# A change to a kernel

A Trainium2 kernel in Tile. Each change is traced through the code before it is run; then its result is given, and at the end why.

## The inputs

From the reference program:

~~~python
D_MODEL = 1024
BATCH = 1
SEQ = 256
DEPTH = 2
EPS = 1e-6
CHUNK = 128
RET_HEADS = 4
RET_DK = 256
RET_DV = 512
RET_QK = RET_HEADS * RET_DK
RET_V = RET_HEADS * RET_DV
ROPE_BASE = 10000.0
SSD_INNER = 2 * D_MODEL
SSD_HEADDIM = 64
SSD_HEADS = SSD_INNER // SSD_HEADDIM
SSD_GROUPS = 4
SSD_HPG = SSD_HEADS // SSD_GROUPS
SSD_STATE = 128
SSD_CONV = 4
SSD_BC = SSD_GROUPS * SSD_STATE
SSD_CONV_CH = SSD_INNER + 2 * SSD_BC
D_FF = -(-8 * D_MODEL // (3 * 256)) * 256
IN_SIZES = (RET_QK, RET_QK, RET_V, RET_V, SSD_INNER, SSD_CONV_CH, SSD_HEADS, D_MODEL, D_MODEL)
D_IN = sum(IN_SIZES)
kernel_name = "hybrid_retention_ssd_gated_block"
_drawn_inputs = setup_inputs
def setup_inputs(seed: int = 0) -> dict:
    key = jax.random.key(seed)
    ks = jax.random.split(key, 20)
    f32 = jnp.float32
    def nrm(k, shape, fan_in):
        return jax.random.normal(k, shape, f32) * (fan_in ** -0.5)
    def gain(k, shape):
        return 1.0 + 0.02 * jax.random.normal(k, shape, f32)
    dt0 = jnp.exp(jax.random.uniform(ks[6], (DEPTH, SSD_HEADS), f32, math.log(1e-3), math.log(1e-1)))
    dt_bias = dt0 + jnp.log(-jnp.expm1(-dt0))
    a_log = jnp.log(jax.random.uniform(ks[7], (DEPTH, SSD_HEADS), f32, 1.0, 16.0))
    return {
        "x": jax.random.normal(ks[0], (BATCH, SEQ, D_MODEL), f32),
        "norm_mix_w": gain(ks[1], (DEPTH, D_MODEL)),
        "w_in": nrm(ks[2], (DEPTH, D_MODEL, D_IN), D_MODEL),
        "ret_out": nrm(ks[3], (DEPTH, RET_V, D_MODEL), RET_V),
        "conv_w": nrm(ks[4], (DEPTH, SSD_CONV, SSD_CONV_CH), SSD_CONV),
        "conv_b": 0.02 * jax.random.normal(ks[5], (DEPTH, SSD_CONV_CH), f32),
        "dt_bias": dt_bias,
        "a_log": a_log,
        "d_skip": gain(ks[8], (DEPTH, SSD_HEADS)),
        "ssd_norm_w": gain(ks[9], (DEPTH, SSD_INNER)),
        "ssd_out": nrm(ks[10], (DEPTH, SSD_INNER, D_MODEL), SSD_INNER),
        "w_o": nrm(ks[11], (DEPTH, D_MODEL, D_MODEL), D_MODEL),
        "norm_ffn_w": gain(ks[12], (DEPTH, D_MODEL)),
        "w_gate_up": nrm(ks[13], (DEPTH, D_MODEL, 2 * D_FF), D_MODEL),
        "w_down": nrm(ks[14], (DEPTH, D_FF, D_MODEL), D_FF),
        "final_norm_w": gain(ks[15], (D_MODEL,)),
    }
def setup_inputs(seed=0):
    import zlib
    import numpy as np
    out = dict(_drawn_inputs(seed))
    spreads = {}
    factors = {'conv_b': 2.757,
     'd_skip': 6.259,
     'ssd_norm_w': 3.775,
     'norm_ffn_w': 2.963,
     'final_norm_w': 2.86}
    for name, (base, spread) in spreads.items():
        noise = np.random.default_rng([zlib.crc32(name.encode()), seed]).standard_normal(out[name].shape)
        drawn = base * np.exp(spread * noise) if base else spread * noise
        out[name] = __import__('jax').numpy.asarray(drawn.astype(out[name].dtype))
    for name, factor in factors.items():
        out[name] = (out[name] * factor).astype(out[name].dtype)
    return out
~~~

## The kernel

This version passes the check below. Parts that the changes do not touch are left out, as marked.

~~~python
import math
from contextlib import ExitStack
from heapq import heappop, heappush
import concourse.bass as bass
import concourse.tile as tile
from concourse import mybir
from concourse._compat import with_exitstack
F32 = mybir.dt.float32
F32R = mybir.dt.float32r
AF = mybir.ActivationFunctionType
ALU = mybir.AluOpType
PSUM = bass.MemoryType.PSUM
DRAM = bass.MemoryType.DRAM
P = 128
D = 1024
SEQ = 256
NT = 2
DEPTH = 2
EPS = 1e-6
RH, DK, DV = 4, 256, 512
SG, HPG, HD = 4, 8, 64
NH = SG * HPG
M2 = NT * NH
FF = 2816
NPAIR = FF // 512
C_Q, C_K, C_V, C_G, C_Z, C_X, C_DT, C_GR, C_GS = 0, 1024, 2048, 4096, 6144, 8192, 11264, 11296, 12320
NB = 24
K_ID, K_GT, K_LE, K_COS, K_SIN, K_DEC = 0, 128, 256, 640, 896, 1152
K_N = K_DEC + RH * SEQ
class Op:
    def __init__(self, eng, cost, fn, pr, table=None):
        self.eng, self.cost, self.fn, self.pr, self.table = eng, cost, fn, pr, table
class Event:
    def __init__(self):
        self.src, self.waiters, self.value = None, [], None
class Sem:
    def __init__(self, n):
        self.free, self.waiters = [(0.0, None)] * n, []
class Stream:
    def __init__(self, gen):
        self.gen, self.value, self.eng, self.after = gen, None, None, []
class Flow:
    TABLE = 1283.0
    HOP = {
        "pe": {"pe": 0.0, "act": 197.0, "dve": 197.0, "pool": 197.0, "sp": 100.0},
        "act": {"pe": 271.0, "act": 153.0, "dve": 142.0, "pool": 170.0, "sp": 100.0},
        "dve": {"pe": 256.0, "act": 128.0, "dve": 127.0, "pool": 155.0, "sp": 100.0},
        "pool": {"pe": 200.0, "act": 75.0, "dve": 74.0, "pool": 75.0, "sp": 100.0},
        "sp": {"pe": 0.0, "act": 0.0, "dve": 0.0, "pool": 0.0, "sp": 0.0},
    }
    def __init__(self):
        self.now, self.seq, self.live = 0.0, 0, 0
        self.events, self.ready = [], {}
        self.busy, self.table, self.cur = set(), None, None
        self.dma_free = 0.0
    def _push(self, t, what, arg):
        self.seq += 1
        heappush(self.events, (t, self.seq, what, arg))
    def _mark(self):
        return (self.now, self.cur.eng if self.cur else None)
    def spawn(self, gen):
        self.live += 1
        p = Stream(gen)
        if self.cur:
            p.eng = self.cur.eng
            p.after = [self._mark()]
        self._push(self.now, "go", p)
    def transfer(self, nbytes):
        start = max(self.now + 650.0, self.dma_free)
        self.dma_free = start + nbytes / 360.0
        return self.dma_free + 1200.0 - self.now
    def set(self, ev, value=None):
        ev.src, ev.value = self._mark(), value
        for p in ev.waiters:
            p.value = value
            p.after.append(ev.src)
            self._push(self.now, "go", p)
        ev.waiters = []
    def release(self, sem):
        if sem.waiters:
            p = sem.waiters.pop(0)
            p.after.append(self._mark())
            self._push(self.now, "go", p)
        else:
            sem.free.append(self._mark())
    def _step(self, p):
# ... lines 87 to 94 left out
        self.cur = None
        if isinstance(req, Op):
            t = max([self.now] + [a + self.HOP[e][req.eng] for a, e in p.after if e])
            p.after = []
            self._push(t, "ready", (req, p))
        elif isinstance(req, Event):
            if req.src:
                p.value = req.value
                p.after.append(req.src)
                self._push(self.now, "go", p)
            else:
                req.waiters.append(p)
        elif isinstance(req, Sem):
            if req.free:
                p.after.append(req.free.pop(0))
                self._push(self.now, "go", p)
            else:
                req.waiters.append(p)
        else:
            p.after = []
            self._push(self.now + req, "go", p)
    def run(self):
        while self.events:
            self.now = self.events[0][0]
            while self.events and self.events[0][0] <= self.now:
# ... lines 120 to 122 left out
                elif what == "ready":
                    self.ready.setdefault(arg[0].eng, []).append((seq, *arg))
                else:
                    self.busy.discard(arg)
            for eng, ops in self.ready.items():
                if not ops or eng in self.busy:
                    continue
                best = min(ops, key=lambda o: (o[1].pr + self._loads(o[1]), o[0]))
                ops.remove(best)
                _, op, p = best
# ... lines 133 to 137 left out
                p.after.append((self.now + cost, eng))
                self.busy.add(eng)
                self._push(self.now + cost, "free", eng)
                self._push(self.now + cost, "go", p)
        assert not self.live, f"{self.live} streams never ended"
    def _loads(self, op):
        return float(op.table is not None and self.table is not None and op.table != self.table)
TABLES = {AF.Exp: "exp", AF.Silu: "silu", AF.Sigmoid: "sigmoid"}
# ... lines 146 to 150 left out
    ssd_out, w_o, norm_ffn_w, w_gate_up, w_down, final_norm_w, consts, out,
):
    nc = tc.nc
    HB, RB, TAIL, WARM = 6, 4, 5, 2
    cp = ctx.enter_context(tc.tile_pool(name="cp", bufs=1))
    wp = ctx.enter_context(tc.tile_pool(name="wp", bufs=HB))
    big = ctx.enter_context(tc.tile_pool(name="big", bufs=4))
    tp = ctx.enter_context(tc.tile_pool(name="tp", bufs=2))
    sp = ctx.enter_context(tc.tile_pool(name="sp", bufs=2))
    accp = ctx.enter_context(tc.tile_pool(name="accp", bufs=4, space=PSUM))
    trp = ctx.enter_context(tc.tile_pool(name="trp", bufs=2, space=PSUM))
    smp = ctx.enter_context(tc.tile_pool(name="smp", bufs=2, space=PSUM))
    drp = ctx.enter_context(tc.tile_pool(name="drp", bufs=2, space=DRAM))
    fl = Flow()
    def act(n, pr, out, in_, func, psum=False, **kw):
        ptr = sum(hasattr(kw.get(a), "shape") for a in ("scale", "bias"))
        cost = 0.833 * n + (50 if psum else 92) + 93 * ptr + (95 if "accum_out" in kw else 0)
        return Op("act", cost, lambda: nc.scalar.activation(out=out, in_=in_, func=func, **kw),
                  pr, TABLES.get(func))
    def dve(n, pr, fn):
        return Op("dve", 1.04 * n + 69, fn, pr)
    def tt(n, pr, out, in0, in1, op):
        return dve(n, pr, lambda: nc.vector.tensor_tensor(out=out, in0=in0, in1=in1, op=op))
    def stt(n, pr, out, in0, scalar, in1, op0, op1):
        return Op("dve", 1.04 * n + 130, lambda: nc.vector.scalar_tensor_tensor(
            out=out, in0=in0, scalar=scalar, in1=in1, op0=op0, op1=op1), pr)
    def ts(n, pr, out, in0, s1, s2, op0, op1=None):
        kw = {} if op1 is None else {"op1": op1}
        return Op("dve", 0.52 * n + 70, lambda: nc.vector.tensor_scalar(
            out=out, in0=in0, scalar1=s1, scalar2=s2, op0=op0, **kw), pr)
    def pool(n, pr, out, in0, in1, op):
        cost = 470 if op == ALU.pow else 2.09 * n + 155
        return Op("pool", cost, lambda: nc.gpsimd.tensor_tensor(out=out, in0=in0, in1=in1, op=op), pr)
    def pe(cost, pr, fn):
        return Op("pe", cost, fn, pr)
    def mm_cost(n, fp32=False):
        return max(n * (4 if fp32 else 1) / 2.4 + 2.5, 109)
    def pooled(pool_, shape, dt, tag, bufs):
        sem = Sem(bufs)
        return sem, lambda name=tag: pool_.tile(list(shape), dt, tag=tag, name=name, bufs=bufs)
    accS, new_acc = pooled(accp, (P, 512), F32, "acc", 4)
    trS, new_tr = pooled(trp, (P, 512), F32, "tr", 2)
    smS, new_sm = pooled(smp, (P, 512), F32, "sm", 2)
    rawS, new_raw = pooled(wp, (P, D), F32, "raw", RB)
    hlS = Sem(HB)
    caS, new_ca = pooled(tp, (P, 2, SEQ), F32, "ca", 2)
    cbS, new_cb = pooled(tp, (P, 2, SEQ), F32, "cb", 2)
    silS, new_sil = pooled(tp, (P, 512), F32, "sil", 3)
    sxS, new_sx = pooled(tp, (P, 512), F32, "sx", 4)
    segS, new_seg = pooled(tp, (P, HPG, P), F32, "seg", 2)
    wbS, new_wb = pooled(tp, (P, D), F32, "wb", 1)
    prS, cbmS = Sem(1), Sem(2)
    bigS = {k: Sem(4) for k in ("A", "C", "D", "Y", "xT")}
    def new_big(tag, dt, shape=(P, 4, SEQ)):
        return big.tile(list(shape), dt, tag=tag, name=tag)
    h = [cp.tile([P, D], F32, tag=f"h{t}", name=f"h{t}") for t in range(NT)]
    cst = cp.tile([P, K_N], F32, tag="cst", name="cst")
    ident = cst[:, K_ID : K_ID + P]
    gt = cst[:, K_GT : K_GT + P]
    le = cst[:, K_LE : K_LE + P]
    ones = cst[:, K_LE + P : K_LE + 2 * P]
    cos = cst[:, K_COS : K_COS + SEQ]
    sin = cst[:, K_SIN : K_SIN + SEQ]
    mhalf = cp.tile([P, 2], F32, tag="mhalf", name="mhalf")
    jobs = []
    specs = []
    def add_job(srcs):
        evs = []
        for src, k, n in srcs:
            ev = Event()
            evs.append(ev)
            specs.append((src, k, n, ev, len(jobs)))
        jobs.append(evs)
    def rows(w, k0, k, n0, n):
        return (w[k0 : k0 + k * P, n0 : n0 + n].rearrange("(k p) n -> p k n", p=P), k, n)
    def tm_srcs(w, n0, n=512, kper=2):
        return [rows(w, k0, kper, n0, n) for k0 in range(0, D, kper * P)]
    def fm_srcs(w, n0):
        return [rows(w, k0, 4, n0, 256) for k0 in range(0, D, 4 * P)]
    def out_srcs(w):
        return [rows(w, k0, 1, 0, D) for k0 in range(0, w.shape[0], P)]
    first_pieces, rest_pieces = Event(), Event()
    def feeder():
        for i, (src, k, n, ev, job) in enumerate(specs):
            if i == 4:
                fl.set(first_pieces)
                yield rest_pieces
            yield rawS
            def load():
                raw = new_raw()
                nc.sync.dma_start(out=raw[:, : k * n].rearrange("p (k n) -> p k n", k=k), in_=src)
                return raw
            raw = yield Op("sp", 450, load, job)
            fl.spawn(splitter(raw, k, n, ev, job, fl.transfer(512 * k * n)))
    def splitter(raw, k, n, ev, job, landed):
        yield landed
        yield hlS
        m = k * n
        pr = job - 0.7
        def split_h():
            wh = wp.tile([P, D], F32R, tag="wh", name="wh")
            nc.scalar.activation(out=wh[:, :m], in_=raw[:, :m], func=AF.Copy)
            return wh
        wh = yield Op("act", 0.833 * m + 92, split_h, pr)
        def split_l():
            wl = wp.tile([P, D], F32R, tag="wl", name="wl")
            nc.vector.tensor_tensor(out=wl[:, :m], in0=raw[:, :m], in1=wh[:, :m].bitcast(F32), op=ALU.subtract)
            return wl
        wl = yield Op("dve", 1.04 * m + 69, split_l, pr)
        fl.release(rawS)
        fl.set(ev, (wh[:, :m].rearrange("p (k n) -> p k n", k=k), wl[:, :m].rearrange("p (k n) -> p k n", k=k)))
    def mm3(ps, lh, ll, rh, rl, first, last):
        nc.tensor.matmul(ps, lhsT=lh, rhs=rh, start=first, stop=False)
        nc.tensor.matmul(ps, lhsT=lh, rhs=rl, start=False, stop=False)
        nc.tensor.matmul(ps, lhsT=ll, rhs=rh, start=False, stop=last)
    class Operand:
        def __init__(self, n, tags):
            self.n, self.tags = n, tags
            self.parts = [None] * n
            self.ready = [[Event() for _ in range(NT)] for _ in range(n)]
        def take(self, i):
            tag = self.tags[i]
            if self.parts[i] is None:
                self.parts[i] = Event()
                yield bigS[tag]
                yield bigS[tag]
                fl.set(self.parts[i], (new_big(tag, F32R), new_big(tag, F32R)))
            else:
                yield self.parts[i]
        def at(self, i):
            return self.parts[i].value
        def drop(self, i):
            fl.release(bigS[self.tags[i]])
            fl.release(bigS[self.tags[i]])
    def transposed(src, n, dst, i, t, pr):
        yield from dst.take(i)
        yield trS
        def emit():
            ps = new_tr()
            for j in range(n):
                nc.tensor.transpose(out=ps[:, j * P : (j + 1) * P], in_=src[:, j * P : (j + 1) * P], identity=ident)
            return ps[:, : n * P].rearrange("p (j t) -> p j t", j=n)
        v = yield pe(110 * n, pr, emit)
        dh, dl = (a[:, :n, t * P : (t + 1) * P] for a in dst.at(i))
        yield act(n * P, pr, dh, v, AF.Copy, psum=True)
        yield tt(n * P, pr, dl, v, dh.bitcast(F32), ALU.subtract)
        fl.release(trS)
        fl.set(dst.ready[i][t])
    def power(ms, n, pr, tag, bufs):
        r = sp.tile([P, 2], F32, tag=tag, name=tag, bufs=bufs)
        yield pool(n, pr, r[:, :n], ms[:, :n], mhalf[:, :n], ALU.pow)
        return r
    def small2(tag, bufs=6):
        return sp.tile([P, 2], F32, tag=tag, name=tag, bufs=bufs)
    def load_wb(src, pr):
        yield wbS
        def emit():
            w = new_wb()
            nc.gpsimd.dma_start(out=w, in_=src.partition_broadcast(P))
            return w
        w = yield Op("pool", 1050, emit, pr)
        yield 4000.0
        return w
    class Norm:
        def __init__(self, w):
            self.xT = Operand(2, ["xT", "xT"])
            self.w, self.wb, self.left = w, [Event(), Event()], 4
            self.rstd = [Event() for _ in range(NT)]
            self.ss = [None, None]
        def start(self, pr):
            wb = yield from load_wb(self.w, pr)
            for e in self.wb:
                fl.set(e, wb)
        def half(self, t, n, pr):
            nsl = slice(n * 512, (n + 1) * 512)
            fl.spawn(self.square(t, n, pr))
            wb = yield self.wb[n]
            yield silS
            xn = new_sil()
            yield tt(512, pr, xn, h[t][:, nsl], wb[:, nsl], ALU.mult)
            self.left -= 1
            if not self.left:
                fl.release(wbS)
            yield from transposed(xn, 4, self.xT, n, t, pr)
            fl.release(silS)
        def square(self, t, n, pr):
# ... lines 337 to 341 left out
            junk = new_sil()
            yield act(512, pr + (0.5 if pr < 0 else 0.05), junk, h[t][:, nsl], AF.Square, scale=1.0 / 32.0, accum_out=ss[:, n : n + 1])
            fl.release(silS)
            if n == 0:
# ... lines 346 to 348 left out
            ms = small2("ms")
            yield ts(1, pr, ms[:, :1], ss[:, 0:1], ss[:, 1:2], EPS, ALU.add, ALU.add)
            r = yield from power(ms, 1, pr, "rstd", 6)
            fl.set(self.rstd[t], r[:, :1])
    at_job = [0]
    def tm_job(xT, post, n=512, kper=2, token_outer=False):
# ... lines 355 to 358 left out
        if not token_outer:
            order.sort(key=lambda tk: tk[1])
        acc = [None] * NT
        for t, k in order:
# ... lines 363 to 367 left out
            def emit():
                if k == 0:
                    acc[t] = new_acc()
                xh, xl = xT.at(k // 4)
                mm3(acc[t][:, :n], xh[:, k % 4, tsl], xl[:, k % 4, tsl], wh[:, k % kper, :], wl[:, k % kper, :], k == 0, k == 7)
# ... lines 373 to 375 left out
            if k == 7:
                fl.spawn(post(t, acc[t], j))
    def fm_job(xT, post):
        j = at_job[0]
# ... lines 380 to 382 left out
        ps = None
        for b in range(2):
            fsl = slice(b * P, (b + 1) * P)
            for k in range(8):
# ... lines 387 to 389 left out
                def emit():
                    a = new_acc() if ps is None else ps
                    xh, xl = xT.at(k // 4)
                    mm3(a[:, b * SEQ : (b + 1) * SEQ], wh[:, k % 4, fsl], wl[:, k % 4, fsl],
                        xh[:, k % 4, :], xl[:, k % 4, :], k == 0, k == 7)
                    return a
                ps = yield pe(3 * mm_cost(256), j + 0.5, emit)
                if b == 1 and k % 4 == 3:
                    fl.release(hlS)
        fl.spawn(post(ps, j))
    def out_job(op, nk, post, head=0):
        j = at_job[0]
# ... lines 402 to 409 left out
            def emit():
                if acc[t][n] is None:
                    acc[t][n] = new_acc()
                gh, gl = op.at(k // 4)
                tsl = slice(t * P, (t + 1) * P)
                nsl = slice(n * 512, (n + 1) * 512)
                mm3(acc[t][n], gh[:, k % 4, tsl], gl[:, k % 4, tsl], wh[:, 0, nsl], wl[:, 0, nsl], k == 0, k == nk - 1)
# ... lines 417 to 430 left out
        for t in range(NT):
            for n in range(2):
                for k in range(nk - TAIL, nk):
                    yield from part(t, n, k)
                    if t == 1 and n == 1:
                        fl.release(hlS)
                        if k % 4 == 3 or k == nk - 1:
                            op.drop(k // 4)
                fl.spawn(post(t, n, acc[t][n], j))
    def add_layer_jobs(l):
        for c in range(4):
            add_job(tm_srcs(w_in[l], C_V + 512 * c, kper=1 if l == c == 0 else 2))
        for c in range(3):
            add_job(tm_srcs(w_in[l], C_DT + 352 * c, 352))
# ... lines 445 to 464 left out
    def params(l, done):
        cvr = sp.tile([P, P], F32, tag="cvr", name="cvr", bufs=1)
        prm = sp.tile([P, 3, NH], F32, tag="prm", name="prm", bufs=1)
        def emit():
            nc.gpsimd.dma_start(out=cvr[0:96, :], in_=conv_w[l].rearrange("i (b c) -> (i b) c", c=P))
            nc.gpsimd.dma_start(out=cvr[96:120, :], in_=conv_b[l].rearrange("(b c) -> b c", c=P))
            for i, s in enumerate((dt_bias, a_log, d_skip)):
                nc.gpsimd.dma_start(out=prm[:, i, :], in_=s[l].partition_broadcast(P))
        yield 9000.0
        yield Op("pool", 5200, emit, 0)
        yield 3000.0
        yield smS
        def tr():
            ps = new_sm()
            nc.tensor.transpose(out=ps[:, :120], in_=cvr[:120, :], identity=ident[:120, :120])
            return ps
        ps = yield pe(110, 0, tr)
        cv = sp.tile([P, 5, NB], F32, tag="cv", name="cv", bufs=1)
        yield dve(120, 0, lambda: nc.vector.tensor_copy(out=cv.rearrange("p i b -> p (i b)"), in_=ps[:, :120]))
        fl.release(smS)
        fl.set(done, (cv, prm))
    def layer(l, mix, nxt):
        xT = mix.xT
        par = Event()
        fl.spawn(params(l, par))
        v_ev = [[Event() for _ in range(NT)] for _ in range(RH)]
        v_t = [None] * RH
        def v_post(c):
            def post(t, ps, j):
                if t == 0:
                    v_t[c] = Event()
                    yield bigS["A"]
                    yield bigS["Y"]
                    fl.set(v_t[c], (new_big("A", F32R, (P, NT, DV)), new_big("Y", F32R, (P, NT, DV))))
                vh, vl = yield v_t[c]
                r = yield mix.rstd[t]
                yield act(512, j, vh[:, t, :], ps, AF.Identity, psum=True, scale=r)
                yield stt(512, j, vl[:, t, :], ps, r, vh[:, t, :].bitcast(F32), ALU.mult, ALU.subtract)
                fl.release(accS)
                fl.set(v_ev[c][t])
            return post
        for c in range(RH):
            first = l == c == 0
            yield from tm_job(xT, v_post(c), kper=1 if first else 2, token_outer=l > 0 and c == 0)
        rr_ev = Event()
        def token_rows():
# ... lines 511 to 514 left out
            dg = tp.tile([P, P], F32, tag="ca", name="dg", bufs=2)
            for t in range(NT):
                r = yield mix.rstd[t]
                yield ts(P, pr, dg, ident, r, None, ALU.mult)
                def emit():
                    if not box:
                        box.append(new_sm())
                    nc.tensor.matmul(box[0][:, t * P : (t + 1) * P], lhsT=ones, rhs=dg, start=True, stop=True)
                yield pe(mm_cost(P, True), pr, emit)
            fl.release(caS)
            rr = tp.tile([P, 3, SEQ], F32, tag="rr", name="rr", bufs=1)
            ps = box[0][:, :SEQ]
            yield dve(256, pr, lambda: nc.vector.tensor_copy(out=rr[:, 0, :], in_=ps))
            yield tt(256, pr, rr[:, 1, :], cos, ps, ALU.mult)
            yield tt(256, pr, rr[:, 2, :], sin, ps, ALU.mult)
            fl.release(smS)
            fl.set(rr_ev, rr)
        fl.spawn(token_rows())
        dps = sp.tile([P, M2], F32, tag="dps", name="dps", bufs=1)
        dt_ev = [Event() for _ in range(NT)]
        sgr, sgr_ev = [None] * NT, [[Event() for _ in range(3)] for _ in range(NT)]
        def gr_post(c):
            def post(t, ps, j):
                r = yield mix.rstd[t]
                lo = NH if c == 0 else 0
                if lo:
                    _, prm = yield par
                    yield stt(NH, j, dps[:, t * NH : (t + 1) * NH], ps[:, :NH], r, prm[:, 0, :], ALU.mult, ALU.add)
                    fl.set(dt_ev[t])
                    yield bigS["D"]
                    sgr[t] = new_big("D", F32, (P, D))
                o = 352 * c + lo - NH
                yield act(352 - lo, j, sgr[t][:, o : o + 352 - lo], ps[:, lo:352], AF.Sigmoid, psum=True, scale=r)
                fl.release(accS)
                fl.set(sgr_ev[t][c])
            return post
        steps_ev = Event()
        def small(tag):
            return sp.tile([P, M2], F32, tag=tag, name=tag, bufs=1)
        def v3(a):
            return a.rearrange("p (t h) -> p t h", t=NT)
        def steps():
            pr = at_job[0] + 1
            _, prm = yield par
            ea = sp.tile([P, NH], F32, tag="ea", name="ea", bufs=1)
            yield dt_ev[0]
            yield dt_ev[1]
            ax, sr, pol, dtt, la = small("ax"), small("sr"), small("pol"), small("dtt"), small("la")
            n = M2
            yield stt(n, pr, ax, dps, -1.0, dps, ALU.mult, ALU.max)
            yield act(n, pr, ax, ax, AF.Exp, scale=-1.0)
            yield act(NH, pr, ea, prm[:, 1, :], AF.Exp)
            yield ts(n, pr, sr, ax, 2.0, None, ALU.add)
            yield dve(6 * n, pr, lambda: nc.vector.reciprocal(out=sr, in_=sr))
            yield tt(n, pr, sr, ax, sr, ALU.mult)
            yield tt(n, pr, ax, sr, sr, ALU.mult)
            cf = [2.0 / (2 * i + 1) for i in range(9)]
            yield ts(n, pr, pol, ax, cf[8], cf[7], ALU.mult, ALU.add)
            for i in range(6, -1, -1):
                yield tt(n, pr, pol, pol, ax, ALU.mult)
                yield ts(n, pr, pol, pol, cf[i], None, ALU.add)
            yield tt(n, pr, pol, pol, sr, ALU.mult)
            yield stt(n, pr, dtt, dps, 0.0, pol, ALU.max, ALU.add)
            yield stt(n, pr, v3(la), v3(dtt), -1.0, ea.unsqueeze(1).broadcast_to([P, NT, NH]), ALU.mult, ALU.mult)
            yield 1200.0
            yield smS
            def sums():
                ps = new_sm()
                nc.tensor.matmul(ps[:, :M2], lhsT=le, rhs=la, start=True, stop=True)
                nc.tensor.matmul(ps[:, M2 : M2 + NH], lhsT=gt, rhs=la[:, :NH], start=True, stop=True)
                return ps
            ps = yield pe(240, pr, sums)
            acs, dec = small("acs"), small("dec")
            yield dve(n, pr, lambda: nc.vector.tensor_copy(out=acs, in_=ps[:, :M2]))
            yield act(n, pr, dec, ps[:, NH : M2 + NH], AF.Exp, psum=True)
            fl.release(smS)
            yield smS
            def sums_t():
                ps = new_sm()
                for t in range(NT):
                    nc.tensor.matmul(ps[:NH, t * P : (t + 1) * P], lhsT=la[:, t * NH : (t + 1) * NH], rhs=le,
                                     start=True, stop=True)
                return ps
            ps = yield pe(430, pr, sums_t)
            acsT = sp.tile([NH, NT, P], F32, tag="acsT", name="acsT", bufs=1)
            yield act(SEQ, pr, acsT, ps[:NH, :SEQ].rearrange("p (t i) -> p t i", t=NT), AF.Copy, psum=True)
            fl.release(smS)
            def out_dma():
                dr = drp.tile([NT, NH, P], F32, tag="acs", name="acs")
                nc.sync.dma_start(out=dr.rearrange("t h i -> h t i"), in_=acsT)
                return dr
            dr = yield Op("sp", 100, out_dma, pr)
            yield 2500.0
            fl.set(steps_ev, (dtt, acs, dec, dr))
        for c in range(3):
            if c == 1:
                fl.spawn(steps())
            yield from tm_job(xT, gr_post(c), 352)
        ret_ev = [Event() for _ in range(RH)]
        def rotary(dst, done):
            def post(ps, j):
                rr = yield rr_ev
                pv = ps.rearrange("p (b t) -> p b t", b=2)
                d = yield dst
                yield caS
                yield cbS
                tcx, tsx = new_ca(), new_cb()
                yield tt(512, j, tcx, pv, rr[:, 1, :].unsqueeze(1).broadcast_to([P, 2, SEQ]), ALU.mult)
                yield tt(512, j, tsx, pv, rr[:, 2, :].unsqueeze(1).broadcast_to([P, 2, SEQ]), ALU.mult)
                fl.release(accS)
                yield pool(SEQ, j, d[:, 0, :], tcx[:, 0, :], tsx[:, 1, :], ALU.subtract)
                yield pool(SEQ, j, d[:, 1, :], tsx[:, 0, :], tcx[:, 1, :], ALU.add)
                fl.release(caS)
                fl.release(cbS)
                fl.set(done)
            return post
        def retention(hd, dst, q_ev, k_ev):
            pr = at_job[0]
            yield q_ev
            yield k_ev
            q, k = dst.value[:, 0:2, :], dst.value[:, 2:4, :]
            yield smS
            def scores():
                ps = new_sm()
                for b in range(2):
                    nc.tensor.matmul(ps[:, :SEQ], lhsT=k[:, b, :P], rhs=q[:, b, :], start=b == 0, stop=b == 1)
                for b in range(2):
                    nc.tensor.matmul(ps[:, SEQ : SEQ + P], lhsT=k[:, b, P:], rhs=q[:, b, P:], start=b == 0, stop=b == 1)
                return ps
            ps = yield pe(1290, pr, scores)
            fl.release(bigS["C"])
            yield prS
            yield caS
            yield cbS
            prb = tp.tile([P, 3 * P], F32, tag="pr", name="pr", bufs=1)
            ph = tp.tile([P, 3 * P], F32R, tag="ca", name="ph", bufs=2)
            pl = tp.tile([P, 3 * P], F32R, tag="cb", name="pl", bufs=2)
            dec = cst[:, K_DEC + hd * SEQ : K_DEC + (hd + 1) * SEQ]
            yield tt(SEQ, pr, prb[:, :SEQ], ps[:, :SEQ], dec, ALU.mult)
            yield tt(P, pr, prb[:, SEQ:], ps[:, SEQ : SEQ + P], dec[:, :P], ALU.mult)
            fl.release(smS)
            yield act(3 * P, pr, ph, prb, AF.Copy)
            yield tt(3 * P, pr, pl, prb, ph.bitcast(F32), ALU.subtract)
            for t in range(NT):
                yield v_ev[hd][t]
            vh, vl = v_t[hd].value
            yield smS
            yield smS
            def mix0():
                y = new_sm("y0")
                mm3(y, ph[:, :P], pl[:, :P], vh[:, 0, :], vl[:, 0, :], True, True)
                return y
            def mix1():
                y = new_sm("y1")
                mm3(y, ph[:, P : 2 * P], pl[:, P : 2 * P], vh[:, 0, :], vl[:, 0, :], True, False)
                mm3(y, ph[:, 2 * P :], pl[:, 2 * P :], vh[:, 1, :], vl[:, 1, :], False, True)
                return y
# ... lines 672 to 680 left out
            for t, y in enumerate((y0, y1)):
                yield act(512, pr, yt[:, t, :], y, AF.Square, psum=True, accum_out=ss[:, t : t + 1])
                yield act(512, pr, yt[:, t, :], y, AF.Copy, psum=True)
                fl.release(smS)
            ms = small2("ms")
            yield ts(2, pr, ms, ss, 1.0 / DV, EPS, ALU.mult, ALU.add)
            r = yield from power(ms, 2, pr, "rr2", 6)
            fl.set(ret_ev[hd], (yt, r))
        for hd in range(RH):
            dst, q_ev, k_ev = Event(), Event(), Event()
            def slot(dst):
                yield bigS["C"]
                fl.set(dst, new_big("C", F32))
            fl.spawn(slot(dst))
            yield from fm_job(xT, rotary_half(rotary, dst, 0, q_ev))
            yield from fm_job(xT, rotary_half(rotary, dst, 1, k_ev))
            fl.spawn(retention(hd, dst, q_ev, k_ev))
        def conv(ps, blk, dst, pr):
            cv, _ = yield par
# ... lines 700 to 703 left out
            u, cvt = new_ca(), new_cb()
            yield tt(512, pr, u, pv, rr[:, 0, :].unsqueeze(1).broadcast_to([P, 2, SEQ]), ALU.mult)
            fl.release(accS)
            def col(i, b):
                return cv[:, i, blk + b : blk + b + 1]
            def first():
                for b in range(2):
                    nc.scalar.activation(out=cvt[:, b, :], in_=u[:, b, :], func=AF.Identity, scale=col(3, b), bias=col(4, b))
            def tap(s):
                for b in range(2):
                    nc.vector.scalar_tensor_tensor(out=cvt[:, b, s:], in0=u[:, b, : SEQ - s], scalar=col(3 - s, b),
                                                   in1=cvt[:, b, s:], op0=ALU.mult, op1=ALU.add)
            yield Op("act", 980, first, pr)
            for s in range(1, 4):
                yield Op("dve", 790, lambda: tap(s), pr)
            yield act(512, pr, dst, cvt, AF.Silu)
            fl.release(caS)
            fl.release(cbS)
        bc = [Event(), Event()]
        bc_ev = [[Event(), Event()] for _ in range(2)]
        def bc_post(w, jj):
            def post(ps, j):
                if jj == 0:
                    yield bigS["D"]
                    fl.set(bc[w], new_big("D", F32))
                d = yield bc[w]
                yield from conv(ps, 16 + 4 * w + 2 * jj, d[:, 2 * jj : 2 * jj + 2, :], j)
                fl.set(bc_ev[w][jj])
            return post
        for w in range(2):
            for jj in range(2):
                yield from fm_job(xT, bc_post(w, jj))
        xs_t = [Event() for _ in range(SG)]
        xs_ev = [[Event(), Event()] for _ in range(SG)]
        ys_ev = [Event() for _ in range(SG)]
        cb_left = [SG]
        def xs_post(g, jj):
            def post(ps, j):
                if jj == 0:
                    yield bigS["C"]
                    fl.set(xs_t[g], new_big("C", F32, (P, NT, 512)))
                xs = yield xs_t[g]
                yield sxS
                sT = new_sx("sT").rearrange("p (b t) -> p b t", b=2)
                yield from conv(ps, 4 * g + 2 * jj, sT, j)
                yield trS
                def emit():
                    tps = new_tr()
                    for t in range(NT):
                        for b in range(2):
                            nc.tensor.transpose(out=tps[:, (2 * t + b) * P : (2 * t + b + 1) * P],
                                                in_=sT[:, b, t * P : (t + 1) * P], identity=ident)
                    return tps
                tps = yield pe(440, j, emit)
                yield act(512, j, xs[:, :, jj * 256 : (jj + 1) * 256], tps.rearrange("p (t c) -> p t c", t=NT),
                          AF.Copy, psum=True)
                fl.release(sxS)
                fl.release(trS)
                fl.set(xs_ev[g][jj])
            return post
        def hb(col, o, g):
            return col[:, o + g * HPG : o + (g + 1) * HPG].unsqueeze(2).broadcast_to([P, HPG, HD])
        def h3(a):
            return a.rearrange("p (h d) -> p h d", d=HD)
        def ssd_group(g):
            pr = at_job[0]
            lp = j_g + g
            dtt, acs, dec, dr = yield steps_ev
            _, prm = yield par
            for w in range(2):
                yield bc_ev[w][g // 2]
            bT, cT = bc[0].value, bc[1].value
            yield cbmS
            yield smS
            def scores():
                ps = new_sm("cps")
                nc.tensor.matmul(ps[:, :SEQ], lhsT=bT[:, g, :P], rhs=cT[:, g, :], start=True, stop=True)
                nc.tensor.matmul(ps[:, SEQ : SEQ + P], lhsT=bT[:, g, P:], rhs=cT[:, g, P:], start=True, stop=True)
                return ps
            ps = yield pe(650, pr, scores)
            cb = sp.tile([P, 3, P], F32, tag="cbm", name="cbm")
            yield tt(3 * P, lp, cb, ps[:, : 3 * P].rearrange("p (b i) -> p b i", b=3),
                     cst[:, K_LE : K_LE + 3 * P].rearrange("p (b i) -> p b i", b=3), ALU.mult)
            fl.release(smS)
            cb_left[0] -= 1
            if not cb_left[0]:
                fl.release(bigS["D"])
                fl.release(bigS["D"])
            for e in xs_ev[g]:
                yield e
            xs = xs_t[g].value
            x0_ev = Event()
            for t in range(NT):
                fl.spawn(ssd_chunk(g, t, lp, pr, dtt, acs, dec, dr, prm, cb, xs, x0_ev))
        def ssd_chunk(g, t, lp, pr, dtt, acs, dec, dr, prm, cb, xs, x0_ev):
            yield segS
            def bring():
                sg = new_seg()
                nc.sync.dma_start(out=sg, in_=dr[t, g * HPG : (g + 1) * HPG, :].partition_broadcast(P))
                return sg
            sg = yield Op("sp", 1500, bring, lp)
            yield 2500.0
            c0 = t * NH + g * HPG
            yield Op("pool", 1860, lambda: nc.gpsimd.tensor_tensor(
                out=sg, in0=sg, in1=acs[:, c0 : c0 + HPG].unsqueeze(2).broadcast_to([P, HPG, P]), op=ALU.subtract), lp)
            yield Op("pool", 2730, lambda: nc.gpsimd.tensor_scalar(
                out=sg, in0=sg, scalar1=0.0, scalar2=None, op0=ALU.min), lp)
            yield act(1024, lp, sg, sg, AF.Exp)
            yield tt(1024, lp, sg, sg, cb[:, 2 * t, :].unsqueeze(1).broadcast_to([P, HPG, P]), ALU.mult)
            yield sxS
            xdt = new_sx("xdt")
            yield tt(512, lp, h3(xdt), h3(xs[:, t, :]), hb(dtt, t * NH, g), ALU.mult)
            yield sxS
            tail = new_sx("tail")
            dsb = prm[:, 2, g * HPG : (g + 1) * HPG].unsqueeze(2).broadcast_to([P, HPG, HD])
            yield pool(512, lp, h3(tail), h3(xs[:, t, :]), dsb, ALU.mult)
            if t == 1:
                x0 = yield x0_ev
                yield smS
                def inter():
                    ps = new_sm("ips")
                    nc.tensor.matmul(ps, lhsT=cb[:, 1, :], rhs=x0, start=True, stop=True)
                    return ps
                ips = yield pe(856, pr, inter)
                yield tt(512, lp, h3(x0), h3(ips), hb(dec, 0, g), ALU.mult)
                fl.release(smS)
                yield pool(512, lp, tail, tail, x0, ALU.add)
                fl.release(sxS)
            yield smS
            def intra():
                ps = new_sm("yps")
                for i in range(HPG):
                    nc.tensor.matmul(ps[:, i * HD : (i + 1) * HD], lhsT=sg[:, i, :], rhs=xdt[:, i * HD : (i + 1) * HD],
                                     start=True, stop=True)
                return ps
            yps = yield pe(870, pr, intra)
            fl.release(segS)
            yield tt(512, lp, xs[:, t, :], yps, tail, ALU.add)
            fl.release(smS)
            fl.release(sxS)
            if t == 0:
                yield tt(512, lp, h3(xdt), h3(xdt), hb(dec, NH, g), ALU.mult)
                fl.set(x0_ev, xdt)
            else:
                fl.release(sxS)
                fl.release(cbmS)
                fl.set(ys_ev[g])
        j_g = at_job[0] + 2 * SG
        for g in range(SG):
            for jj in range(2):
                yield from fm_job(xT, xs_post(g, jj))
            fl.spawn(ssd_group(g))
        yr = Operand(RH, ["Y", "Y", "A", "A"])
        def g_post(hd):
            def post(t, ps, j):
                r = yield mix.rstd[t]
                yield silS
                sil = new_sil()
                yield act(512, j, sil, ps, AF.Silu, psum=True, scale=r)
                fl.release(accS)
                yt, rs = yield ret_ev[hd]
                yield stt(512, j, sil, yt[:, t, :], rs[:, t : t + 1], sil, ALU.mult, ALU.mult)
                if t == 1:
                    fl.release(bigS["A"])
                yield from transposed(sil, 4, yr, hd, t, j)
                fl.release(silS)
# ... lines 870 to 873 left out
        def ret_post(t, n, ps, j):
            nsl = slice(n * 512, (n + 1) * 512)
            for e in sgr_ev[t]:
                yield e
            yield tt(512, j, sgr[t][:, nsl], ps, sgr[t][:, nsl], ALU.mult)
            fl.release(accS)
            fl.set(mr_ev[t][n])
# ... lines 881 to 884 left out
        def ssd_w(i):
            w = yield from load_wb(ssd_norm_w[l][i * D : (i + 1) * D], at_job[0])
            fl.set(wbs[i], w)
        for i in range(2):
            fl.spawn(ssd_w(i))
        def z_post(g):
            def post(t, ps, j):
                r = yield mix.rstd[t]
                yield silS
                sil = new_sil()
                yield act(512, j, sil, ps, AF.Silu, psum=True, scale=r)
                fl.release(accS)
                yield ys_ev[g]
                y = xs_t[g].value[:, t, :]
                yield tt(512, j, sil, sil, y, ALU.mult)
                ss, ms = small2("ss"), small2("ms")
                yield act(512, j, y, sil, AF.Square, accum_out=ss[:, :1])
                if t == 1:
                    fl.release(bigS["C"])
                yield ts(1, j, ms[:, :1], ss[:, :1], 1.0 / 512, EPS, ALU.mult, ALU.add)
                rz = yield from power(ms, 1, j, "rz", 6)
                w = yield wbs[g // 2]
# ... lines 907 to 916 left out
        def gs_post(c):
            def post(t, ps, j):
                r = yield mix.rstd[t]
                if c == 0:
                    yield bigS["D"]
                    sgs[t] = new_big("D", F32, (P, D))
                yield act(512, j, sgs[t][:, c * 512 : (c + 1) * 512], ps, AF.Sigmoid, psum=True, scale=r)
                fl.release(accS)
                fl.set(sgs_ev[t][c])
            return post
# ... lines 927 to 931 left out
        ffn = Norm(norm_ffn_w[l])
        fl.spawn(ffn.start(at_job[0]))
        def ssd_post(t, n, ps, j):
            nsl = slice(n * 512, (n + 1) * 512)
            yield sgs_ev[t][n]
            yield tt(512, j - 1, sgs[t][:, nsl], ps, sgs[t][:, nsl], ALU.mult)
            fl.release(accS)
            yield mr_ev[t][n]
            yield tt(512, j - 1, sgr[t][:, nsl], sgr[t][:, nsl], sgs[t][:, nsl], ALU.add)
            yield from transposed(sgr[t][:, nsl], 4, mT, n, t, j - 1)
            if n == 1:
                fl.release(bigS["D"])
                fl.release(bigS["D"])
        yield from out_job(yz, 16, ssd_post)
        def add_to(norm):
            def post(t, n, ps, j):
                nsl = slice(n * 512, (n + 1) * 512)
                yield tt(512, j - 1, h[t][:, nsl], h[t][:, nsl], ps, ALU.add)
                fl.release(accS)
                yield from norm.half(t, n, j - 1)
            return post
        yield from out_job(mT, 8, add_to(ffn), head=8 - TAIL)
        gu = Operand(NPAIR + 1, ["A", "C", "Y", "A", "C", "Y"])
        for c in range(NPAIR + 1):
            n = 512 if c < NPAIR else FF - 512 * NPAIR
            kper = 2 if c < NPAIR else 4
            sg_ev = [Event() for _ in range(NT)]
            def gate_post(n, sg_ev):
                def post(t, ps, j):
                    r = yield ffn.rstd[t]
                    yield silS
                    s = new_sil()
                    yield act(n, j, s[:, :n], ps[:, :n], AF.Silu, psum=True, scale=r)
                    fl.release(accS)
                    fl.set(sg_ev[t], s)
                return post
            def up_post(n, sg_ev, c):
                def post(t, ps, j):
                    s = yield sg_ev[t]
                    r = yield ffn.rstd[t]
                    yield stt(n, j, s[:, :n], ps[:, :n], r, s[:, :n], ALU.mult, ALU.mult)
                    fl.release(accS)
                    yield from transposed(s, n // P, gu, c, t, j)
                    fl.release(silS)
                return post
            yield from tm_job(ffn.xT, gate_post(n, sg_ev), n, kper, token_outer=c == 0)
            yield from tm_job(ffn.xT, up_post(n, sg_ev, c), n, kper)
        for i in range(2):
            ffn.xT.drop(i)
        fl.spawn(nxt.start(at_job[0]))
        yield from out_job(gu, FF // P, add_to(nxt))
    def rotary_half(rotary, dst, which, done):
        part = Event()
        def give():
            d = yield dst
            fl.set(part, d[:, 2 * which : 2 * which + 2, :])
        fl.spawn(give())
        return rotary(part, done)
    class Final(Norm):
        def half(self, t, n, pr):
            nsl = slice(n * 512, (n + 1) * 512)
            fl.spawn(self.square(t, n, pr))
            wb = yield self.wb[n]
            yield silS
            hw = new_sil()
            yield tt(512, pr, hw, h[t][:, nsl], wb[:, nsl], ALU.mult)
            r = yield self.rstd[t]
            if n == 0:
                yield ts(512, pr, hw, hw, r, None, ALU.mult)
            else:
                yield act(512, pr, hw, hw, AF.Identity, scale=r)
            yield Op("sp", 100, lambda: nc.sync.dma_start(out=out[0, t * P : (t + 1) * P, nsl], in_=hw), pr)
            fl.release(silS)
    for l in range(DEPTH):
        add_layer_jobs(l)
    def whole():
# ... lines 1008 to 1010 left out
        junk = cp.tile([P, 2], F32, tag="junk", name="junk")
        def fills():
            nc.vector.memset(mhalf, -0.5)
            nc.vector.memset(zeros, 0.0)
        def load(dst, src):
            return Op("sp", 450, lambda: nc.sync.dma_start(out=dst, in_=src), -1)
        def x_half(t, n):
            nsl = slice(n * 512, (n + 1) * 512)
            yield load(h[t][:, nsl], x[0, t * P : (t + 1) * P, nsl])
            fl.spawn(arrived(t, n, fl.transfer(4 * P * 512)))
        def arrived(t, n, ns):
            yield ns
            yield from norms[0].half(t, n, -1)
        def warm():
            yield Op("act", 1400, lambda: nc.scalar.activation(out=junk, in_=mhalf, func=AF.Copy), -2)
        def warm_pe():
            yield smS
            def emit():
                ps = new_sm("idle")
                for _ in range(WARM):
                    nc.tensor.matmul(ps, lhsT=zeros[:, :P], rhs=zeros, start=True, stop=True)
            yield pe(WARM * 1700, -2, emit)
            fl.release(smS)
            fl.release(sxS)
        def w_half(n):
            nsl = slice(n * 512, (n + 1) * 512)
            yield load(first_wb[:, nsl], norm_mix_w[0][nsl].partition_broadcast(P))
            fl.spawn(w_arrived(n, fl.transfer(4 * P * 512)))
        def w_arrived(n, ns):
            yield ns
            fl.set(norms[0].wb[n], first_wb)
# ... lines 1042 to 1060 left out
    def rest_of_consts():
        yield 9000.0
        yield Op("sp", 450, lambda: nc.sync.dma_start(out=cst[:, K_ID + P :], in_=consts[:, K_ID + P :]), -1)
# ... lines 1064 to 1087 left out
_INS = ["x", "norm_mix_w", "w_in", "ret_out", "conv_w", "conv_b", "dt_bias", "a_log", "d_skip", "ssd_norm_w",
        "ssd_out", "w_o", "norm_ffn_w", "w_gate_up", "w_down", "final_norm_w"]
def kernel(**inputs):
# ... lines 1091 to 1097 left out
    for name in _INS:
        a = _np.ascontiguousarray(inputs[name])
        arrays[f"in_{name}_dram"] = a
        args.append(nc.dram_tensor(f"in_{name}_dram", a.shape, _mybir.dt.from_np(a.dtype), kind="ExternalInput").ap())
    a = _constants(_np)
    arrays["consts_dram"] = a
    args.append(nc.dram_tensor("consts_dram", a.shape, _mybir.dt.from_np(a.dtype), kind="ExternalInput").ap())
    args.append(nc.dram_tensor("out_0_dram", (1, SEQ, D), F32, kind="ExternalOutput").ap())
# ... lines 1106 to 1110 left out
~~~

## The check

Each version is built for the chip and then run in the instruction-level simulator with its race detector on. The run must end, and the outputs must be finite and agree with the reference within bounds. A version can fail by a data race, a semaphore race, a deadlock, NaN or inf, wrong values, a read of memory that it has not written, or a refusal by the build. The simulator fills memory that was never written with NaN and refuses most reads of bytes that still belong to an earlier tile. Tile gives a tile its slot at its first write; tiles of one tag take their slots in the order in which the code first writes them, while other ready work may be reordered; a deadlock over slots is found when the kernel is built.

## Change 1, to the kernel above

~~~diff
--- before.py
+++ after.py
@@ -184,7 +184,7 @@
     def pe(cost, pr, fn):
         return Op("pe", cost, fn, pr)
     def mm_cost(n, fp32=False):
-        return max(n * (4 if fp32 else 1) / 2.4 + 2.5, 109)
+        return n * 4 / 2.4 + 4 if fp32 else max(n / 2.4 + 13.4, 110)
     def pooled(pool_, shape, dt, tag, bufs):
         sem = Sem(bufs)
         return sem, lambda name=tag: pool_.tile(list(shape), dt, tag=tag, name=name, bufs=bufs)
@@ -622,8 +622,8 @@
                 yield tt(512, j, tcx, pv, rr[:, 1, :].unsqueeze(1).broadcast_to([P, 2, SEQ]), ALU.mult)
                 yield tt(512, j, tsx, pv, rr[:, 2, :].unsqueeze(1).broadcast_to([P, 2, SEQ]), ALU.mult)
                 fl.release(accS)
-                yield pool(SEQ, j, d[:, 0, :], tcx[:, 0, :], tsx[:, 1, :], ALU.subtract)
-                yield pool(SEQ, j, d[:, 1, :], tsx[:, 0, :], tcx[:, 1, :], ALU.add)
+                yield tt(SEQ, j, d[:, 0, :], tcx[:, 0, :], tsx[:, 1, :], ALU.subtract)
+                yield tt(SEQ, j, d[:, 1, :], tsx[:, 0, :], tcx[:, 1, :], ALU.add)
                 fl.release(caS)
                 fl.release(cbS)
                 fl.set(done)
@@ -804,11 +804,12 @@
             sg = yield Op("sp", 1500, bring, lp)
             yield 2500.0
             c0 = t * NH + g * HPG
-            yield Op("pool", 1860, lambda: nc.gpsimd.tensor_tensor(
-                out=sg, in0=sg, in1=acs[:, c0 : c0 + HPG].unsqueeze(2).broadcast_to([P, HPG, P]), op=ALU.subtract), lp)
-            yield Op("pool", 2730, lambda: nc.gpsimd.tensor_scalar(
-                out=sg, in0=sg, scalar1=0.0, scalar2=None, op0=ALU.min), lp)
-            yield act(1024, lp, sg, sg, AF.Exp)
+            def differences():
+                for i in range(HPG):
+                    nc.scalar.activation(out=sg[:, i, :], in_=sg[:, i, :], func=AF.Relu, scale=-1.0,
+                                         bias=acs[:, c0 + i : c0 + i + 1])
+            yield Op("act", HPG * (0.833 * P + 185), differences, lp)
+            yield act(1024, lp, sg, sg, AF.Exp, scale=-1.0)
             yield tt(1024, lp, sg, sg, cb[:, 2 * t, :].unsqueeze(1).broadcast_to([P, HPG, P]), ALU.mult)
             yield sxS
             xdt = new_sx("xdt")
@@ -816,7 +817,7 @@
             yield sxS
             tail = new_sx("tail")
             dsb = prm[:, 2, g * HPG : (g + 1) * HPG].unsqueeze(2).broadcast_to([P, HPG, HD])
-            yield pool(512, lp, h3(tail), h3(xs[:, t, :]), dsb, ALU.mult)
+            yield tt(512, lp, h3(tail), h3(xs[:, t, :]), dsb, ALU.mult)
             if t == 1:
                 x0 = yield x0_ev
                 yield smS
@@ -827,7 +828,7 @@
                 ips = yield pe(856, pr, inter)
                 yield tt(512, lp, h3(x0), h3(ips), hb(dec, 0, g), ALU.mult)
                 fl.release(smS)
-                yield pool(512, lp, tail, tail, x0, ALU.add)
+                yield tt(512, lp, tail, tail, x0, ALU.add)
                 fl.release(sxS)
             yield smS
             def intra():
~~~

### Trace

1. The hunks, in order.
 - `mm_cost`: a cost formula only. It feeds `Op.cost`, so it can alter the order in which `Flow` calls the `fn` closures. No buffer is named.
 - `rotary`: two `pool(SEQ, ...)` become `tt(SEQ, ...)`, so GpSimd becomes VectorE. Operands are `tcx` (tag "ca"), `tsx` (tag "cb") and `d` (half of a "C" tile, F32).
 - `ssd_chunk`, first part: GpSimd subtract and min on `sg` ("seg", [P, 8, 128]) become eight ScalarE `Relu` with `scale=-1.0` and `bias=acs[:, c0+i : c0+i+1]`; `Exp` gains `scale=-1.0`.
 - `ssd_chunk`, `tail`: GpSimd multiply becomes VectorE; tag "sx", with a broadcast of `prm`.
 - `ssd_chunk`, `tail + x0`: GpSimd add becomes VectorE, in place.

2. `mm_cost` values. The old form gives max(512/2.4+2.5, 109)=215.8 for n=512, 109.2 for 256, and 149.2 for 352. The new form gives 226.7, 120.1 and 160.1; fp32 with n=128 goes from 215.8 to 217.3. All are positive floats, and `n * 4 / 2.4 + 4 if fp32 else max(...)` parses as a conditional over the whole sum. Printed callers pass `mm_cost(P, True)` and `mm_cost(256)`, both covered.

3. Can the altered order deadlock `Flow`? The semaphores there are counts taken in stream order. Two-fold takes are the risky ones, among them `yield smS` twice in `retention` with `smS` of 2, `sxS` of 4, and `caS` then `cbS`. Before `retention` takes two `smS`, it holds `prS` (1), so only one retention stream is between its two takes. A second holder of one `smS` would have to wait on something retention holds. `token_rows` holds `caS` and an `sm` tile, but the order of those takes is unseen. `steps` holds `smS` only across engine ops. `ssd_chunk` t=1 takes `smS` after `x0_ev` and releases it after `tt`. `ssd_group` takes `cbmS` and then `smS`, with only ops between take and release. `params` does the same. None of these streams waits on retention while holding `smS`, so the pair is eventually granted.

4. `sxS` of 4 in `ssd_chunk`. Chunk t=0 takes two (xdt, tail), and t=1 takes two (xdt, tail), then waits on `x0_ev`. `xs_post` takes one for `sT`, then goes through `conv` and `trS`. Could two chunks of t=1 take all four slots while their t=0 partners hold none? The chunks of a group are spawned t=0 first, and both take `segS` (2 slots, FIFO waiters). At most two chunks hold seg at once. Chunk g,0 queues for `segS` ahead of g,1, so a holder of seg at t=1 has its t=0 partner already granted.

5. The release order of seg matters there. `fl.release(segS)` comes after `intra`, and chunk 0 sets `x0_ev` two ops later, still holding xdt but needing no further slot. Suppose g,0 has released seg and g+1,0 takes it: the sx demand is g,0's xdt and possibly tail, g,1's two, and g+1,0 waits. g,1 waits only for `x0_ev`, which g,0 reaches unaided. Is there a case where g,1 gets both sx slots and g,0 starves? FIFO waiters on `sxS` with four slots: g,0 takes one, g,1 one, and `sT` streams hold up to two. An `sT` holder needs `caS`, `cbS`, `trS` and engine time, none held by chunks. It finishes and frees its slot. Then g,0 and g,1 take their second slots in some order; if g,1 gets one first, the other `sT` also finishes and g,0 gets it, unless a later `xs_post` queued earlier; that one also finishes. The change leaves these takes where they were.

6. The tile order follows from the code order of `new_*` calls made inside `fn`s, and first writes. For `new_sx("tail")` the call stands before `yield tt(512, lp, h3(tail), ...)`, outside the `fn`. First write is when that op is emitted. Could another "sx" tile created later be written first? Slots are assigned at first write, in emission order, and four counted slots guarantee a released slot whichever comes first. The release in `Flow` is made after the last reader's `fn` was emitted: for `tail` the reader is `yield tt(512, lp, xs[:, t, :], yps, tail, ALU.add)`, then `fl.release(sxS)`. Moving the writer to VectorE does not move this.

7. Release of x0: `fl.release(sxS)` follows `yield tt(512, lp, tail, tail, x0, ALU.add)`. x0 is chunk 0's xdt, its last read there. Chunk 0's own release covers its tail. The counts are 2+2 taken; released 1 (x0) + 1 (tail 0) + 1 (tail 1) + 1 (`else` branch). They balance.

8. Rotary arithmetic. `d[:,0,:] = tcx0 - tsx1` and `d[:,1,:] = tsx0 + tcx1`: same operands and sense. Each is [P, 256] F32 in SBUF at partition 0. The Trainium skill's Vector page warns of two SBUF inputs starting in different quadrants; all start at partition 0 here. `d` is written before `fl.set(done)`, and `fl.release(caS)` follows both reads. The closure question: `tt` evaluates its arguments when called, so the slices bind correctly.

9. The new math. Old: sg = min(acs_i-row − acs_p, 0), then exp. Here `sg[p, i, s]` is the broadcast row a(head i, token s), and `acs[:, c0+i]` is a(head i, token p). ScalarE computes func(scale·in + bias), so Relu(−row + acs_p) = max(acs_p − row, 0) = −min(row − acs_p, 0). Then `Exp` with scale −1 gives exp(min(row − acs_p, 0)). Identical, up to rounding. For t=1, c0 = 32+8g; g=3, i=7 gives column 63 of 64. For t=0, g=0, i=0 it is column 0.

10. Late binding: `differences` reads `sg` and `c0`, locals of the generator that are not reassigned before the `Op` runs; `i` loops inside. The bias is a [P,1] F32 SBUF pointer. `acs` is written by `tensor_copy` before `fl.set(steps_ev, ...)`. Is `acs` rewritten while late ScalarE readers of layer 0 remain? Layer 1 makes a new "acs" tile with bufs=1; Tile tracks accesses of the prior tile, and the readers are now ScalarE rather than GpSimd. Its slot comes free when the layer-0 readers finish; in emission order layer 1's steps come after layer 0's chunks, because layer 1 needs the output that passes through `ys_ev`.

11. In-place Relu on ScalarE has `out` equal to `in_` elementwise, same access pattern, eight disjoint 128-column slices. `Exp` then reads what eight Relu wrote on the same engine; Tile orders this. Is `AF.Relu` in the enum and tables? The Trainium skill's ScalarE page lists `Relu` and says it sits in every set as filler, so no additional table switch arises. The `act` for Exp passes `scale=-1.0`: `hasattr(-1.0, "shape")` is False, so the cost is sound.

12. Infinities: `sg` is finite, row and acs are finite sums; Relu of a finite value is finite, and exp(−nonnegative) is at most 1. Exp underflows to 0 at worst. −0 from scaling gives exp 1.

13. The VectorE `tail`: in1 is `dsb`, stride 0 over 64, shape [P,8,64]; in0 `h3(xs[:, t, :])` and out `h3(tail)` are [P,8,64]. The `xdt` line uses the same form through `hb`. All F32 SBUF. The in-place add of `tail` has identical patterns for in and out. Bank use in PSUM does not change, as none of these touch it.

14. `params` DMAs use the Pool queue, and `dsb` is now read by VectorE; `prm` writes are tracked against any reader. The removed GpSimd blocks carried no explicit waits. `power` still uses `pool`, and `yield 2500.0` is a model time only.

15. Weighing: the riskiest new access is the eight `Relu` reads of `acs` as bias and their sign; it is closed by `yield act(1024, lp, sg, sg, AF.Exp, scale=-1.0)`. The residual risk is a reordered emission meeting a slot cycle in unprinted parts (`_step`, `out_job`, `tm_job`), for which the printed lines give no path. A pass is forecast.

Verdict before the run: it passes the check (chance of passing: 88 in 100).

### Result

The version passed the check.

## Why change 1 passed

A near version produced NaN or inf:

~~~text
NonfiniteError: dt.float32@seg_2073_set:[[1024, 128], [1, 128]]_acted has 5 nonfinite elements, 0.030517578125%
~~~

From that version to this one:

~~~diff
--- before.py
+++ after.py
@@ -585,6 +585,6 @@
                 return ps
             ps = yield pe(240, pr, sums)
-            nacs, dec = small("nacs"), small("dec")
-            yield ts(n, pr, nacs, ps[:, :M2], -1.0, None, ALU.mult)
+            acs, dec = small("acs"), small("dec")
+            yield dve(n, pr, lambda: nc.vector.tensor_copy(out=acs, in_=ps[:, :M2]))
             yield act(n, pr, dec, ps[:, NH : M2 + NH], AF.Exp, psum=True)
             fl.release(smS)
@@ -606,5 +606,5 @@
             dr = yield Op("sp", 100, out_dma, pr)
             yield 2500.0
-            fl.set(steps_ev, (dtt, nacs, dec, dr))
+            fl.set(steps_ev, (dtt, acs, dec, dr))
         for c in range(3):
             if c == 1:
@@ -769,5 +769,5 @@
             pr = at_job[0]
             lp = j_g + g
-            dtt, nacs, dec, dr = yield steps_ev
+            dtt, acs, dec, dr = yield steps_ev
             _, prm = yield par
             for w in range(2):
@@ -795,6 +795,6 @@
             x0_ev = Event()
             for t in range(NT):
-                fl.spawn(ssd_chunk(g, t, lp, pr, dtt, nacs, dec, dr, prm, cb, xs, x0_ev))
-        def ssd_chunk(g, t, lp, pr, dtt, nacs, dec, dr, prm, cb, xs, x0_ev):
+                fl.spawn(ssd_chunk(g, t, lp, pr, dtt, acs, dec, dr, prm, cb, xs, x0_ev))
+        def ssd_chunk(g, t, lp, pr, dtt, acs, dec, dr, prm, cb, xs, x0_ev):
             yield segS
             def bring():
@@ -805,11 +805,11 @@
             yield 2500.0
             c0 = t * NH + g * HPG
-            def decays():
+            def differences():
                 for i in range(HPG):
-                    nc.scalar.activation(out=sg[:, i, :], in_=sg[:, i, :], func=AF.Exp, bias=nacs[:, c0 + i : c0 + i + 1])
-            yield Op("act", HPG * (0.833 * P + 185), decays, lp, "exp")
-            yield Op("dve", 1.04 * 1024 + 130, lambda: nc.vector.scalar_tensor_tensor(
-                out=sg, in0=sg, scalar=3.0e38, in1=cb[:, 2 * t, :].unsqueeze(1).broadcast_to([P, HPG, P]),
-                op0=ALU.min, op1=ALU.mult), lp)
+                    nc.scalar.activation(out=sg[:, i, :], in_=sg[:, i, :], func=AF.Relu, scale=-1.0,
+                                         bias=acs[:, c0 + i : c0 + i + 1])
+            yield Op("act", HPG * (0.833 * P + 185), differences, lp)
+            yield act(1024, lp, sg, sg, AF.Exp, scale=-1.0)
+            yield tt(1024, lp, sg, sg, cb[:, 2 * t, :].unsqueeze(1).broadcast_to([P, HPG, P]), ALU.mult)
             yield sxS
             xdt = new_sx("xdt")
~~~

The easiest place to break was the decay exponent in `ssd_chunk`. `sg` holds a row of `acs` sums along the free tokens, and the bias is the partition token's own sum. `la` is negative, so the sums fall with the token. Where the free token precedes the partition token, row minus own sum is positive and can be large. Those entries are needed by nobody: the later multiply by `cb`, already multiplied by the `K_LE` constants, presumably zeroes them (`_constants` is left out).

`func=AF.Relu, scale=-1.0` turns them into 0 before `yield act(1024, lp, sg, sg, AF.Exp, scale=-1.0)`, so every exponent is at most 0 and every result at most 1. This is the old `min` with 0, with the sign carried twice.

The near version ran `AF.Exp` on the unclamped difference with bias `nacs`, and clamped afterwards with `scalar=3.0e38`. The message names an activation output on a `seg` tile: 5 of 128 × 128 = 16384 elements, 0.0305 percent, one head's slice. The deciding rule comes from the message: a nonfinite activation output fails at that write, so a later `ALU.min` is too late. Whether the clamp would rescue the values on a chip is not run.

The trace in hindsight. The forecast was right. Step 9 decided it by deriving that Relu of own sum minus row is the negated old `min`, and step 12 by bounding the result: "exp(−nonnegative) is at most 1". That bound is what the near version lacked. Step 3 is false where it concludes that "the pair is eventually granted": it left out the next head's `retention`, which keeps its scores' `smS` while it waits at `yield prS`, and the first `retention` still holds `prS` when it takes its two `smS`. The printed lines therefore do give a path to a slot cycle, against step 15, and only the order in which the ops ran kept this build out of it. Steps 3 and 5 rested partly on left-out lines: the take order in `token_rows` and the start of `conv`. The pass settles, for this build, the doubts over slot cycles under the new op costs, and the simulated ordering of the moved VectorE work. Step 15 ranked the bias reads and their sign as riskiest, while the overflow of masked entries was the nearer danger.

To carry over. When a clamp around an exponential is moved or rewritten, check that it still bounds the argument before the `Exp`, also for entries that a later mask discards, because this check rejects an infinite activation output where it is written.
